# A change to a kernel

A Trainium2 kernel in raw Bass. Each change is traced through the code before it is run; then its result is given, and at the end why.

## The inputs

From the reference program:

~~~python
D_MODEL = 1024
BATCH = 1
SEQ = 512
DEPTH = 1
CHUNK = 64
Q_BLOCK = 128
HEAD_DIM = 64
H_DIFF = 4
H_FOX = 6
H_CHUNK = 6
N_PREV_CHUNKS = 8
REL_CLIP = 128
D_FF = 2816
CONV_WIDTH = 3
PLE_DIM = 256
EPS = 1e-6
NEG_INF = -1e30
W_DIFF = H_DIFF * HEAD_DIM
W_FOX = H_FOX * HEAD_DIM
W_CHUNK = H_CHUNK * HEAD_DIM
MIX_WIDTH = W_DIFF + W_FOX + W_CHUNK
IN_SIZES = (W_DIFF,) * 5 + (W_FOX,) * 3 + (H_FOX,) + (W_CHUNK,) * 3
IN_COLS = sum(IN_SIZES)
IN_SPLITS = tuple(int(c) for c in np.cumsum(IN_SIZES)[:-1])
ALIBI_SLOPES = tuple(2.0 ** (-8.0 * (h + 1) / H_DIFF) for h in range(H_DIFF))
SSD_EXPAND = 2
D_SSD = SSD_EXPAND * D_MODEL
SSD_HEADDIM = 64
SSD_HEADS = D_SSD // SSD_HEADDIM
SSD_GROUPS = 8
SSD_STATE = 128
SSD_CONV = 4
SSD_CHUNK = 128
D_XBC = D_SSD + 2 * SSD_GROUPS * SSD_STATE
POOL_WINDOWS = (2, 4, 8, 16)
POOL_GROUPS = len(POOL_WINDOWS)
D_POOL = D_MODEL
POOL_GDIM = D_POOL // POOL_GROUPS
N_BRANCHES = 2
N_EXPERTS = 64
TOP_K = 8
N_EXPERT_GROUPS = 8
def setup_inputs(seed=0):
    out = dict(first_inputs(seed))
    for name, value in second_inputs(seed + 1).items():
        if name != "x":
            out[name + "_2"] = value
    return out
def setup_inputs(seed=0):
    import zlib
    import numpy as np
    out = dict(_drawn_inputs(seed))
    spreads = {}
    factors = {'rel_bias': 3.892,
     'ln_ple': 3.96,
     'norm_mix_g_2': 6.093,
     'conv_b_2': 48.312,
     'D_skip_2': 64.0,
     'ssd_norm_g_2': 51.416,
     'pool_scale_2': 20.559,
     'final_norm_g_2': 7.783,
     'conv_b': 3.03,
     'norm_ffn_g_2': 8.0,
     'router_bias_2': 8.0}
    for name, (base, spread) in spreads.items():
        noise = np.random.default_rng([zlib.crc32(name.encode()), seed]).standard_normal(out[name].shape)
        drawn = base * np.exp(spread * noise) if base else spread * noise
        out[name] = __import__('jax').numpy.asarray(drawn.astype(out[name].dtype))
    for name, factor in factors.items():
        out[name] = (out[name] * factor).astype(out[name].dtype)
    return out
~~~

## The kernel

This version passes the check below. Parts that the changes do not touch are left out, as marked.

~~~python
import math
from contextlib import ExitStack
import concourse.bass as bass
from concourse import mybir
P = 128
T = 512
D = 1024
KD = D // P
TT = T // P
HD = 64
N_DIFF, N_FOX, N_CHUNK = 4, 6, 6
HEADS = N_DIFF + N_FOX + N_CHUNK
FF = 2816
FT = FF // P
# ... lines 15 to 21 left out
E = 64
# ... lines 23 to 27 left out
COLUMN_SIZES = [
# ... lines 29 to 32 left out
    ("norm_ffn", KD), ("router_bias", E), ("final_norm", KD),
]
SHAPE_SIZES = [("ident", P), ("ones_d", P), ("ones_g", P), ("ones_h", P), ("tri", P), ("ones", P),
# ... lines 36 to 39 left out
    at, found = 0, {}
# ... lines 41 to 56 left out
def two_blocks(nc, A, out_T, u_rows, y_rows):
# ... lines 58 to 63 left out
    with ctx:
# ... lines 65 to 67 left out
        def S(name):
            if name not in sems:
                sems[name] = ctx.enter_context(nc.semaphore(name))
            return sems[name]
# ... lines 72 to 76 left out
        hn = sb("hn", [P, KD, T])
        sq_at = nc.sbuf_base
        sq = sb("sq", [P, 4, T])
# ... lines 80 to 86 left out
        banks = [ctx.enter_context(nc.psum_tensor(f"bank{i}", [P, 512], f32)) for i in range(8)]
# ... lines 88 to 104 left out
        def col(name, i=0, n=1):
            return cols[:, COLS[name][0] + i:COLS[name][0] + i + n]
# ... lines 107 to 109 left out
        ident, ones, tri = const("ident"), const("ones"), const("tri")
# ... lines 111 to 143 left out
        def pt_slot(u):
            return sq[:, u % 8, :] if u % 8 < 4 else att["pt2"][:, u % 8 - 4, :]
# ... lines 146 to 174 left out
        ssd["th"] = sq[:, 2:4, :]
        late = lay(dtk["end"], gs=(16, T), tmp=(2, T), y_sq=(4, T))
        Y_SQ, Y_INV = late["y_sq"], sq[:, 2:4, :]
# ... lines 178 to 197 left out
        moe = lay(0, gu=(4, 2 * KD * FE), dn=(4, 2 * D))
        moe.update(lay(4 * KD * FE, ut=(TT, D), choice=(TT, TOP, E), prod=(TT, TOP, E)))
# ... lines 200 to 204 left out
        moe.update(lay(moe["end"], ssg=(2, FE), sup=(2, FE), shid=(2, FE), shT=(2, 2 * P), sc=(TT, E), ch=(TT, E), mk=(TT, E),
                       left=(TT, E), sel=(TT, E), start=(TT, E), best=(TT, E), gone=(TT, 4, EG), nb=(E,), bend=(E,),
# ... lines 207 to 210 left out
        moe["X"] = hn[:, 0:4, :].rearrange("p (a b) n -> p a (b n)", a=2)
        moe["xT"] = hn[:, 4:8, :].rearrange("p (a b) n -> p a (b n)", a=2)
        moe["y"] = moe["sy"] = sq.rearrange("p (a b) n -> p a (b n)", a=2)
# ... lines 214 to 217 left out
        PLAN_COLS, _ = places([(name, 1) for name in ("lane", "pos", "free", "pairs", "minus", "half", "back", "expert", "last",
                                                      "new", "first", "needed", "key", "fourth", "fourths", "runs")] +
                              [("bstart", E), ("junk", E), ("order", P), ("in1", TT * TOP), ("in2", TT * TOP),
                               ("in3", TT * TOP), ("at", TT * TOP)])
        def pcol(name):
            at, width = PLAN_COLS[name]
            return inv_flat[:, at:at + width]
        PLAN_ROWS, plan_rows = places([("expert", P), ("lane", P), ("free", P), ("needed", MAX_BLOCKS), ("runs", 1),
                                       ("pairs", 1)])
# ... lines 227 to 233 stand in the diff
        LAST_INV = sq[:, :, 0:P]
        u32, i32 = mybir.dt.uint32, mybir.dt.int32
        def ints(name, n, dt):
            return ctx.enter_context(nc.sbuf_tensor(name, [P, n], dt))
        gix = ints("gix", TT * 8, u32)
        eix = ints("eix", TT * TOP, u32)
# ... lines 240 to 304 left out
        for half in range(2):
# ... lines 306 to 320 left out
        for half in range(2):
# ... lines 322 to 328 left out
        for half in range(2):
# ... lines 330 to 360 left out
        for half in range(2):
# ... lines 362 to 364 left out
        for half in range(2):
            add_panel(one(A["w_out_2"], 0, KD, 512 * half, 512 * half + 512), S("product"), PRODUCTS["wo2"] + 4 * half + 4,
                      2 - half, [br_panel + 3] if half == 0 else None)
        router_panel = add_panel(one(A["w_router"], 0, KD, 0, E), S("product"), PRODUCTS["router"] + 1, 0)
# ... lines 369 to 428 left out
        def s_freed(i):
            g, j = divmod(i, 6)
# ... lines 431 to 442 left out
        for v in range(STEPS):
            pair, qt = divmod(v, TT)
# ... lines 445 to 466 left out
        def _(sp):
# ... lines 468 to 484 left out
            def run(m):
                return (sp.value_load(plan[0:1, bass.ds(m + PLAN["expert"], 1)], min_val=0, max_val=E - 1),
# ... lines 487 to 529 left out
            for tt in range(TT):
                for half, (done, value) in enumerate((("norm_out", KD * NORM_OUT["n6"]), ("half_out", 0))):
                    sp.wait_ge(S(done), value + tt + 1)
                    sp.dma_start(out_T[4 * half * P:4 * (half + 1) * P, tt * P:(tt + 1) * P].rearrange("(k p) n -> p k n", p=P),
                                 hn[:, 4 * half:4 * half + 4, tt * P:(tt + 1) * P]).then_inc(S("stored"), 16)
            sp.wait_ge(S("stored"), 16 * 2 * TT)
        @block.gpsimd
        def _(pool_eng):
# ... lines 538 to 604 left out
            pool_eng.wait_ge(S("act_made"), ACT_MADE["g2_row"])
# ... lines 606 to 668 left out
        def _(pe):
# ... lines 670 to 726 left out
            def norm_spread(name):
                pe.wait_ge(S("norm_inv"), NORMS[name] + 1)
                for tt in range(TT):
                    ins = nc.tensor.matmul(banks[NORM][:, tt * P:(tt + 1) * P], NORM_INV[:, tt:tt + 1].to_broadcast([P, P]),
                                           ident, start=True, stop=True)
# ... lines 732 to 745 left out
            for t, (kind, pn, c, width) in enumerate(Z_GROUPS[:FORGET]):
# ... lines 747 to 752 left out
                if kind == "v":
                    now = slice(c * P, (c + 1) * P)
# ... lines 755 to 767 left out
            def late_part(t, k0, k1):
                kind, pn, c, width = Z_GROUPS[t]
                high, low = z_weights(pn, "high"), z_weights(pn, "low")
                now = slice(c * P, (c + 1) * P)
# ... lines 772 to 964 left out
            pe.wait_ge(S("act_made"), ACT_MADE["dtp_done"])
            pe.wait_ge(S("dtp_sums"), 1)
            for c in range(TT):
                ins = nc.tensor.transpose(banks[6][:, 96 * c:96 * c + 96], dtk["dtp"][0:96, c * P:(c + 1) * P],
                                          ident[0:96, 0:96])
# ... lines 970 to 996 left out
            pe.wait_ge(S("act_made"), ACT_MADE["tok_done"])
# ... lines 998 to 1010 left out
            for g in range(SG):
                s = g % 2
                pe.wait_ge(S("xbc_done"), 4 * g + 4)
                for c in range(TT):
                    n = TT * g + c
                    now = slice(c * P, (c + 1) * P)
                    if n >= 1:
                        pe.wait_ge(S("xtok_done"), n)
                    for i in range(2):
                        nc.tensor.transpose(banks[2][:, i * P:(i + 1) * P], ssd["xs"][:, 2 * s + i, now], ident)
                    nc.tensor.transpose(banks[2][:, 2 * P:3 * P], ssd["B"][:, s, now], ident)\
# ... lines 1022 to 1024 left out
                    nc.tensor.matmul(banks[3][:, 0:P], ssd["B"][:, s, now], ssd["C"][:, s, now], start=True,
# ... lines 1026 to 1028 left out
                    for j in range(HPG):
                        hd = HPG * g + j
                        ins = nc.tensor.matmul(banks[4][:, j * P:(j + 1) * P],
                                               CUM_PICK[2 * SH:4 * SH, hd:hd + 1].to_broadcast([2 * SH, P]),
                                               cum_parts[2 * SH:4 * SH, now], start=True, stop=True)
# ... lines 1034 to 1041 left out
                    for j in range(HPG):
                        out = banks[5 + j // 2][HD * (j % 2):HD * (j % 2) + HD, now]
# ... lines 1044 to 1112 left out
            for half in range(2):
                pe.wait_ge(S("h_done"), 3 * KD + half + 2)
                for i in range(4):
                    k = 5 * KD + 4 * half + i
                    ins = nc.tensor.matmul(banks[1 + half][:, i * P:(i + 1) * P], mod[:, k:k + 1].to_broadcast([P, P]), ident,
                                           start=True, stop=True)
            ins.then_inc(S("pe_made"), 1)
            norm_sums("n5", ("sum", 6, 7))
            norm_spread("n5")
            panel_here(pe, router_panel)
# ... lines 1123 to 1135 stand in the diff
                    bank = banks[4 + (2 * tt + half) % 4]
                    if tt >= 2:
                        pe.wait_ge(S("ut_done"), 2 * (tt - 2) + half + 1)
                    for q in range(4):
                        ins = nc.tensor.transpose(bank[:, q * P:(q + 1) * P], hn[:, 4 * half + q, tt * P:(tt + 1) * P],
                                                  ident)
                    ins.then_inc(S("ut_ready"), 1)
            def shared_up(tt):
                if tt >= 2:
                    pe.wait_ge(S("sh_up"), tt - 1)
                product(banks[tt % 2][:, :], lambda k: hn[:, k, tt * P:(tt + 1) * P], lambda k: moe["sgu"][:, k, :],
                        KD).then_inc(S("sh_gu"), 1)
            def shared_transposes(tt):
                pe.wait_ge(S("sh_hid"), tt + 1)
                if tt == 0:
                    pe.wait_ge(S("act_made"), ACT_MADE["sc_done"])
                if tt >= 1:
                    pe.wait_ge(S("sh_hT"), tt)
                for f in range(2):
                    ins = nc.tensor.transpose(banks[2][:, f * P:(f + 1) * P],
                                              moe["shid"][:, tt % 2, f * P:(f + 1) * P], ident)
# ... lines 1157 to 1159 left out
            def shared_down(tt):
                pe.wait_ge(S("h_done"), 4 * KD)
                for half in range(2):
# ... lines 1163 to 1166 left out
                    for q in range(4):
                        nc.tensor.matmul(banks[4 + (2 * tt + half) % 4][:, q * P:(q + 1) * P],
                                         h[:, 4 * half + q, tt * P:(tt + 1) * P], ident, start=q == 0, stop=False)
# ... lines 1170 to 1176 left out
            def counts():
                pe.wait_ge(S("selected"), 1)
                sel = moe["sel"].rearrange("p t e -> p (t e)")
                nc.tensor.matmul(banks[3][:, 0:TT * E], const("before"), sel, start=True, stop=False)
                for back in range(1, TT):
                    nc.tensor.matmul(banks[3][:, back * E:TT * E], ones, sel[:, 0:(TT - back) * E], start=False,
                                     stop=back == TT - 1)
                for tt in range(TT):
                    ins = nc.tensor.matmul(banks[3][:, TT * E:(TT + 1) * E], ones, moe["sel"][:, tt, :], start=tt == 0,
# ... lines 1186 to 1190 left out
            def plan_in_rows():
# ... lines 1192 to 1195 left out
                nc.tensor.matmul(banks[3][0:1, PLAN["needed"]:PLAN["runs"]], pcol("needed"),
                                 ident.rearrange("p (i c) -> p i c", c=2)[:, :, 1], start=True, stop=True)\
                  .then_inc(S("up_through"), 1)
                nc.tensor.matmul(banks[3][0:1, PLAN["runs"]:PLAN["pairs"]], pcol("new"), ones[:, 0:1], start=True,
                                 stop=True).then_inc(S("pe_made"), 1)
# ... lines 1201 to 1229 left out
            def block_transposes(b, p, gathers, half):
                if half == 0:
                    pe.wait_ge(S(f"x_gathered{p}"), gathers * 16)
                for q in range(4):
                    c = (4 * half + q) * P
                    ins = nc.tensor.transpose(banks[half][:, q * P:(q + 1) * P], moe["X"][:, p, c:c + P], ident)
# ... lines 1236 to 1253 left out
            def hidden_transposes(b, p):
                pe.wait_ge(S("moe_hid"), b + 1)
                for f in range(2):
                    ins = nc.tensor.transpose(banks[4][:, f * P:(f + 1) * P],
                                              moe["hid"][:, p, :].rearrange("p (r f) -> p f r", f=2)[:, f, :], ident)
# ... lines 1259 to 1299 left out
        def _(act):
# ... lines 1301 to 1303 left out
            def z_high_part(pn):
                if pn < len(Z_PANELS):
# ... lines 1306 to 1308 left out
                    nc.scalar.activation(z_weights(pn, "high"), z_weights(pn, "whole"), ACT.Copy)\
                      .then_inc(S("w_high"), 1)
            def squares(name, ready, k0=0, k1=KD):
                for k in range(k0, k1):
# ... lines 1313 to 1315 left out
                    nc.scalar.activation(sq[:, k % 4, :], h[:, k, :], ACT.Square).then_inc(S("norm_sq"), 1)
# ... lines 1317 to 1322 left out
            def shifted(name, first):
                for k in range(KD):
                    act.wait_ge(S("norm_mul"), KD * (NORMS[name] - NORMS["n4"]) + k + 1)
                    nc.scalar.activation(hn[:, k, :], hn[:, k, :], ACT.Identity,
# ... lines 1327 to 1332 left out
            def rounded_tiles(name, out):
                for k in range(KD):
                    act.wait_ge(S("norm_out"), KD * NORM_OUT[name] + k + 1)
                    nc.scalar.activation(out[:, k, :], hn[:, k, :], ACT.Copy).then_inc(S("x_high"), 1)
# ... lines 1337 to 1340 left out
            nc.scalar.activation(LAM_EXP, LAM_DOT, ACT.Exp).then_inc(S("act_made"), 1)
# ... lines 1342 to 1350 left out
            for t, (kind, pn, c, width) in enumerate(Z_GROUPS[:FORGET]):
# ... lines 1352 to 1355 left out
                if kind == "qk":
                    if j >= 4:
                        act.wait_ge(S("qk_sum"), j - 3)
                    nc.scalar.activation(sq[:, j % 4, :], bank[:, :], ACT.Square).then_inc(S("qk_sq"), 1)
# ... lines 1360 to 1364 left out
                nc.scalar.activation(att["V"][:, c, v0:v0 + width], bank[:, 0:width], ACT.Copy)\
# ... lines 1366 to 1369 left out
            nc.scalar.activation(fgt["x"][0:N_FOX, :], banks[FORGET_BANK][0:N_FOX, :], ACT.Identity,
                                 bias=col("fgate")[0:N_FOX, :]).then_inc(S("v_done"), 1)
# ... lines 1372 to 1378 left out
            nc.scalar.activation(fgt["l"][0:N_FOX, :], fgt["l"][0:N_FOX, :], ACT.Ln, bias=1.0)\
              .then_inc(S("act_made"), 1)
            def late_v_copied(v):
# ... lines 1382 to 1384 left out
                nc.scalar.activation(att["V"][:, c, v0:v0 + width], banks[LATE_V_BANK][:, 0:width], ACT.Copy)\
# ... lines 1386 to 1393 left out
            def transposed(u):
# ... lines 1395 to 1400 left out
                nc.scalar.activation(pt_slot(u)[:, 0:W], banks[4 + u % 2][:, 0:W], ACT.Copy).then_inc(S("pt_done"), 1)
            def heads_out(pair):
                act.wait_ge(S("o_ready"), TT * pair + TT)
                nc.scalar.activation(hn[:, pair, :], banks[6 + pair % 2][:, :], ACT.Copy).then_inc(S("o_done"), 1)
# ... lines 1405 to 1411 left out
            def round_heads(pair):
                act.wait_ge(*((S("qk_done"), N_QK + pair + 1) if pair < N_DIFF // 2 else (S("o_done"), pair + 1)))
                nc.scalar.activation(wo_x_high[:, pair, :], hn[:, pair, :], ACT.Copy).then_inc(S("x_high"), 1)
            for v in range(STEPS + 4):
# ... lines 1416 to 1430 left out
                if v == 11:
                    act.wait_ge(S("o_done"), N_DIFF // 2)
                    for i in range(2):
                        nc.scalar.activation(inv[:, i, :], hn[:, i, :], ACT.Square).then_inc(S("qk_sq"), 1)
# ... lines 1435 to 1440 left out
            def high_part(pair):
# ... lines 1442 to 1444 left out
                nc.scalar.activation(up_high(pair), up_columns(pair, slot(up_panels[pair // 2], 512)), ACT.Copy)\
# ... lines 1446 to 1456 left out
            nc.scalar.activation(C_ACT, col("c", 0, KD), ACT.Silu).then_inc(S("act_made"), 1)
# ... lines 1458 to 1463 left out
            for p in range(FT):
                for part in range(2):
# ... lines 1466 to 1469 left out
                    ch = FT * part + p
                    nc.scalar.activation(ffn["cv"][:, i % 6, :], banks[i % 6][:, :], ACT.Identity,
                                         scale=col("conv_w", 2 * 2 * FT + ch), bias=col("conv_b", ch))\
# ... lines 1473 to 1477 left out
            def unit_high(j):
# ... lines 1479 to 1481 left out
                nc.scalar.activation(unit_weights(j, "high"), unit_weights(j, "whole"), ACT.Copy)\
                  .then_inc(S("w_high"), 1)
            def hidden_parts(k0, k1):
                for k in range(k0, k1):
                    act.wait_ge(S("hid_done"), FT)
                    nc.scalar.activation(hidden_high(k), ffn["hid"][:, k, :], ACT.Copy).then_inc(S("hid_high"), 1)
# ... lines 1488 to 1501 left out
            for t in range(KD):
# ... lines 1503 to 1507 left out
                nc.scalar.activation(ple["gt"][:, t % 2, :], banks[2 * (t % 3)][:, :], ACT.Sigmoid)\
# ... lines 1509 to 1512 left out
            def in2_high_part(u):
# ... lines 1514 to 1516 left out
                nc.scalar.activation(in2_part(u, "high"), in2_part(u, "whole"), ACT.Copy).then_inc(S("w_high"), 1)
# ... lines 1518 to 1520 left out
            for k in range(KD):
                act.wait_ge(S("norm_mul"), KD if k == KD - 1 else k + 1)
                nc.scalar.activation(in2_x[k][:, :], hn[:, k, :], ACT.Identity, bias=mod[:, k:k + 1]).then_inc(S("x_high"), 1)
            nc.scalar.activation(EXP_A, col("A_log")[0:SH, :], ACT.Exp).then_inc(S("act_made"), 1)
            act.wait_ge(S("product"), PRODUCTS["x"] + 1)
            nc.scalar.activation(pool["raw"][0:SH, :], banks[0][0:SH, :], ACT.Identity,
                                 bias=col("dt_bias")[0:SH, :]).then_inc(S("x_copied"), 1)
# ... lines 1528 to 1533 left out
            nc.scalar.activation(pool["ab"][0:SH, :], pool["l"][0:SH, :], ACT.Ln, bias=1.0)\
              .then_inc(S("act_made"), 1)
            act.wait_ge(S("pads"), 2)
            for i in range(1, 9):
# ... lines 1538 to 1540 left out
                nc.scalar.activation(pool["x"][:, (i - 1) % 2, PAD:PAD + T], banks[i % 6][:, :], ACT.Copy)\
# ... lines 1542 to 1545 left out
            nc.scalar.activation(dtk["dtp"][2 * SH:3 * SH, :], pool["a"][0:SH, :], ACT.Exp, scale=-1.0)\
              .then_inc(S("act_made"), 1)
            act.wait_ge(S("pe_made"), PE_MADE["tok_ready"])
            act.wait_ge(S("dtp_sums"), 3)
            nc.scalar.activation(cum_parts[2 * SH:3 * SH, :], cum_high[0:SH, :].bitcast(f32), ACT.Copy)
            nc.scalar.activation(dtk["tok"], banks[6][:, 0:TT * 96].rearrange("p (c n) -> p c n", n=96),
                                 ACT.Copy).then_inc(S("act_made"), 1)
            for t in range(KD):
                act.wait_ge(S("product"), PRODUCTS["pool"] + t + 1)
                act.wait_ge(S("product"), PRODUCTS["pool"] + 2 * (t // 2) + 2)
                nc.scalar.activation(mix["pooled"][:, t, :], banks[t % 6][:, :], ACT.Copy,
                                     scale=col("pool_scale", t)).then_inc(S("pool_out"), 1)
# ... lines 1558 to 1565 left out
            def read_tile(i):
                g, j = divmod(i, 6)
# ... lines 1568 to 1579 left out
                ch = {0: 2 * g, 1: 2 * g + 1, 2: 16 + g, 3: 24 + g}[j]
                buf = {0: ssd["xs"][:, 2 * s, :], 1: ssd["xs"][:, 2 * s + 1, :], 2: ssd["B"][:, s, :],
                       3: ssd["C"][:, s, :]}[j]
                nc.scalar.activation(buf, banks[i % 2][:, :], ACT.Identity, scale=col("conv_w2", 3 * 32 + ch),
                                     bias=col("conv_b2", ch)).then_inc(S("s_tap3"), 1)
# ... lines 1585 to 1589 left out
            def copy_gate(t, bank):
                act.wait_ge(S("product"), PRODUCTS["gates"] + t + 1)
                nc.scalar.activation(gate_tile(t), banks[bank][:, :], ACT.Copy).then_inc(S("gs_copied"), 1)
# ... lines 1593 to 1597 left out
            for g in range(SG):
                for c in range(TT):
# ... lines 1600 to 1604 left out
                    nc.scalar.activation(ssd["xtok"][:, n % 2, :], banks[2][:, 0:3 * P], ACT.Copy)\
# ... lines 1606 to 1623 left out
            def br_high_part(k):
# ... lines 1625 to 1629 left out
                nc.scalar.activation(br_weights(k, "high"), br_weights(k, "whole"), ACT.Copy).then_inc(S("w_high"), 1)
            def yn_high_part(k):
# ... lines 1632 to 1636 left out
                nc.scalar.activation(yn_high_tile(k), mix["yn"][:, k, :], ACT.Copy).then_inc(S("y_high"), 1)
# ... lines 1638 to 1657 left out
            for k in range(2, 16):
                yn_high_part(k)
                br_high_part(k)
                if 4 <= k < 4 + KD:
                    act.wait_ge(S("yn_done"), 2 * SG)
                    nc.scalar.activation(pooled_high_tile(k - 4), mix["pooled"][:, k - 4, :], ACT.Copy)\
                      .then_inc(S("pooled_high"), 1)
                if k < 10:
                    for t in (2 * k - 4, 2 * k - 3):
                        act.wait_ge(S("gs_copied"), t + 1)
                        nc.scalar.activation(gate_tile(t), gate_tile(t), ACT.Sigmoid).then_inc(S("gs_done"), 1)
# ... lines 1669 to 1674 left out
            for k in range(KD):
                act.wait_ge(S("mixed"), KD + 2 * k + 2)
                nc.scalar.activation(mixed_high[:, k, :], hn[:, k, :], ACT.Copy).then_inc(S("x_high"), 1)
            after_wo2 = lambda k: (S("h_done"), 3 * KD + k + 1)
            high_weights("wo2", 2, S("product"), PRODUCTS["wo2"] + 2)
            squares("n5", after_wo2, 0, 2)
            high_weights("wo2", 3, S("product"), PRODUCTS["wo2"] + 4)
            squares("n5", after_wo2, 2)
            act.wait_ge(S("pe_made"), PE_MADE["g2_spread"])
            nc.scalar.activation(moe["g2"][:, 0:512], banks[1][:, :], ACT.Copy)
# ... lines 1685 to 1691 stand in the diff
                    columns = moe["ut"][:, tt, :].rearrange("p (k r) -> p k r", k=KD)
                    nc.scalar.activation(columns[:, :, HD * half:HD * half + HD],
                                         banks[4 + (2 * tt + half) % 4][:, :].rearrange("p (r k) -> p k r", k=KD),
                                         ACT.Copy).then_inc(S("ut_done"), 1)
                act.wait_ge(S("ut_done"), 2 * tt + 2)
                act.dma_start(u_rows[tt * P:(tt + 1) * P, :], moe["ut"][:, tt, :]).then_inc(S("u_stored"), 16)
            row_tiles(0)
            act.wait_ge(S("ch_done"), 1)
            nc.scalar.activation(moe["sc"], banks[2][:, 0:TT * E].rearrange("p (t e) -> p t e", e=E), ACT.Copy)\
              .then_inc(S("act_made"), 1)
            for tt in range(1, TT):
                row_tiles(tt)
            def shared_gate(tt):
                act.wait_ge(S("sh_gu"), tt + 1)
                if tt >= 2:
                    act.wait_ge(S("sh_hid"), tt - 1)
                nc.scalar.activation(moe["ssg"][:, tt % 2, :], banks[tt % 2][:, 0:FE], ACT.Silu)
                nc.scalar.activation(moe["sup"][:, tt % 2, :], banks[tt % 2][:, FE:2 * FE], ACT.Copy)\
                  .then_inc(S("sh_up"), 1)
            def shared_hidden(tt):
# ... lines 1712 to 1714 left out
                nc.scalar.activation(moe["shT"][:, tt % 2, :], banks[2][:, 0:2 * P], ACT.Copy).then_inc(S("sh_hT"), 1)
            def shared_out(tt):
                if tt >= 2:
                    act.wait_ge(S(f"shared_stored{tt % 2}"), 16)
                for half in range(2):
                    act.wait_ge(S("sh_y"), 2 * tt + half + 1)
                    nc.scalar.activation(moe["sy"][:, tt % 2, 512 * half:512 * half + 512],
                                         banks[4 + (2 * tt + half) % 4][:, :], ACT.Copy).then_inc(S("y_copied"), 1)
# ... lines 1723 to 1736 left out
            def block_rows(b, p):
                for half in range(2):
                    act.wait_ge(S("moe_tr"), b * 2 + (half + 1))
                    nc.scalar.activation(moe["xT"][:, p, 512 * half:512 * half + 512], banks[half][:, :], ACT.Copy)\
# ... lines 1741 to 1756 left out
            nc.scalar.activation(RECIP[:, 0:TT], EPS_COLUMN.to_broadcast([P, TT]), ACT.Sqrt)
            def last_half(tt):
                act.wait_ge(S("acc_T"), 2 * tt + 2)
                for q in range(4):
                    ins = nc.scalar.activation(hn[:, 4 + q, tt * P:(tt + 1) * P], banks[2 * tt + 1][:, q * P:(q + 1) * P],
                                               ACT.Copy, scale=col("final_norm", 4 + q))
# ... lines 1763 to 1774 left out
        def _(dve):
# ... lines 1776 to 1785 left out
            def apply_norm(name, gain, done):
# ... lines 1787 to 1789 left out
                for k in range(KD):
                    nc.vector.scalar_tensor_tensor(hn[:, k, :], h[:, k, :], gain(k), banks[NORM][:, :], ALU.mult,
                                                   ALU.mult).then_inc(S("norm_" + done), 1)
            def low_parts(high, first):
                for k in range(KD):
                    dve.wait_ge(S("x_high"), first + k + 1)
                    nc.vector.tensor_tensor(x_low[:, k, :], hn[:, k, :], high[:, k, :].bitcast(f32), ALU.subtract)\
                      .then_inc(S("x_low"), 1)
            def add_squares(name, k):
# ... lines 1799 to 1801 left out
                nc.vector.tensor_tensor(SQ_SUM, sq[:, 0, :] if k == 1 else SQ_SUM, sq[:, k % 4, :], ALU.add)\
                  .then_inc(S("norm_added"), 1)
            dve.wait_ge(S("cols_in"), 16)
            nc.vector.tensor_scalar(col("conv_w2", 0, 5 * 32), col("conv_w2", 0, 5 * 32), 0.5, None, ALU.mult)\
              .then_inc(S("prepared"), 1)
            for i in range(2):
                nc.vector.tensor_tensor_reduce(out=inv[:, 1, 64 * i:64 * i + 64], in0=col("lam", 128 * i, 64),
                                               in1=col("lam", 128 * i + 64, 64), scale=1.0, scalar=0.0,
                                               op0=ALU.mult, op1=ALU.add, accum_out=LAM_DOT[:, i:i + 1])\
                  .then_inc(S("prepared"), 1)
            nc.vector.tensor_scalar(SUBLN, col("subln"), 1.0 - LAM_INIT, None, ALU.mult).then_inc(S("prepared"), 1)
            for k in range(1, KD):
                add_squares("n1", k)
            apply_norm("n1", lambda k: col("ln_mix", k), "out")
            low_parts(z_x_high, 0)
            dve.wait_ge(S("act_made"), ACT_MADE["lam_exp"])
# ... lines 1818 to 1830 left out
            for t, (kind, *_) in enumerate(Z_GROUPS[:FORGET]):
                if kind == "qk":
# ... lines 1833 to 1835 left out
                    nc.vector.scalar_tensor_tensor(att["qk"][:, j, :], banks[t % 6][:, :],
                                                   col("qk_gain", QK_GAIN[j]), inv[:, j % 2, :], ALU.mult,
                                                   ALU.mult).then_inc(S("qk_done"), 1)
                    j += 1
            def forget_sums():
                dve.wait_ge(S("act_made"), ACT_MADE["fg_ln"])
                x, l = fgt["x"][0:N_FOX, :], fgt["l"][0:N_FOX, :]
                step(nc.vector.scalar_tensor_tensor(x, x, 0.0, l, ALU.min, ALU.subtract))
                step(nc.vector.tensor_tensor_scan(l, ones[0:N_FOX, 0:1].to_broadcast([N_FOX, T]), x, 0.0, ALU.mult,
# ... lines 1845 to 1883 left out
            def sub_normed(i):
                dve.wait_ge(S("qk_sum"), N_QK + i + 2)
                nc.vector.scalar_tensor_tensor(hn[:, i, :], hn[:, i, :], SUBLN, banks[SUB_BANK][:, :], ALU.mult, ALU.mult)\
                  .then_inc(S("qk_done"), 1)
            def heads_low(pair):
                dve.wait_ge(S("x_high"), KD + pair + 1)
                nc.vector.tensor_tensor(x_low[:, pair, :], hn[:, pair, :], wo_x_high[:, pair, :].bitcast(f32), ALU.subtract)\
# ... lines 1891 to 1921 left out
            apply_norm("n2", lambda k: col("ln_ffn", k), "out")
# ... lines 1923 to 1937 left out
            dve.wait_ge(S("act_made"), ACT_MADE["c_act"])
            for i in range(2 * FT):
                p, part = divmod(i, 2)
                ch = FT * part + p
                cv, u = ffn["cv"][:, i % 6, :], banks[i % 6]
                dve.wait_ge(S("tap2"), i + 1)
                for back in (1, 2):
                    nc.vector.scalar_tensor_tensor(cv[:, back:T], u[:, 0:T - back],
                                                   col("conv_w", (2 - back) * 2 * FT + ch), cv[:, back:T],
# ... lines 1947 to 1960 left out
            for half in range(2):
# ... lines 1962 to 1968 left out
                if half == 0:
                    dve.wait_ge(S("ada_columns"), 2 * N_ADA)
                    nc.vector.tensor_tensor(mod[:, :], banks[NORM][:, 0:N_ADA * KD], col("b_ada", 0, N_ADA * KD),
                                            ALU.add).then_inc(S("mod_done"), 1)
            apply_norm("n3", lambda k: col("ln_ple", k), "out")
# ... lines 1974 to 1990 left out
            modulated("n4", col("norm_mix", 0, KD), KD)
            for k in range(KD):
                dve.wait_ge(S("x_high"), 4 * KD + k + 1)
                nc.vector.scalar_tensor_tensor(x_low[:, k, :], hn[:, k, :], mod[:, k:k + 1], in2_x[k][:, :].bitcast(f32),
                                               ALU.add, ALU.subtract).then_inc(S("x_low"), 1)
            dve.wait_ge(S("act_made"), ACT_MADE["dt_ln"])
            dve.wait_ge(S("act_made"), ACT_MADE["expA"])
# ... lines 1998 to 2000 left out
            for c in range(TT):
                now = slice(c * P, (c + 1) * P)
                counted_step(nc.vector.tensor_tensor_scan(sums[:, now], ones[0:SH, :], pool["a"][0:SH, now], 0.0,
                                                          ALU.mult, ALU.add))
            steps_done()
            for c in range(TT):
                now = slice(c * P, (c + 1) * P)
                nc.vector.tensor_scalar(pool["a"][0:SH, now], sums[:, now], sums[:, (c + 1) * P - 1:(c + 1) * P],
# ... lines 2009 to 2011 left out
            nc.vector.tensor_tensor(CUM_PICK[2 * SH:4 * SH, :], ident[2 * SH:4 * SH, 2 * SH:3 * SH],
                                    ident[2 * SH:4 * SH, 3 * SH:4 * SH], ALU.add).then_inc(S("dtp_sums"), 1)
# ... lines 2014 to 2042 left out
            def read_tile(i):
                nonlocal taps
                g, j = divmod(i, 6)
# ... lines 2046 to 2054 left out
                ch = {0: 2 * g, 1: 2 * g + 1, 2: 16 + g, 3: 24 + g}[j]
# ... lines 2056 to 2058 left out
                for back in (1, 2, 3):
                    nc.vector.scalar_tensor_tensor(buf[:, back:T], banks[i % 2][:, 0:T - back],
                                                   col("conv_w2", (3 - back) * 32 + ch), buf[:, back:T], ALU.mult,
# ... lines 2062 to 2069 left out
            dve.wait_ge(S("act_made"), ACT_MADE["tok_done"])
            for i in range(6):
                read_tile(i)
            for g in range(SG):
                s = g % 2
                for c in range(TT):
                    n = TT * g + c
                    b = n % 2
                    now = slice(c * P, (c + 1) * P)
                    per_head = lambda first: dtk["tok"][:, c, first + HPG * g:first + HPG * g + HPG]\
                        .unsqueeze(2).to_broadcast([P, HPG, HD])
# ... lines 2081 to 2099 left out
                    nc.vector.tensor_tensor(heads(ssd["CE"][:, b, :], P), heads(ssd["Ex"][:, b, :], P),
                                            ssd["C"][:, s, now].unsqueeze(1).to_broadcast([P, HPG, P]), ALU.mult)\
# ... lines 2102 to 2104 left out
                    nc.vector.tensor_tensor(heads(ssd["L"][:, b, :], P), heads(ssd["L"][:, b, :], P),
                                            ssd["CB"][:, b, :].unsqueeze(1).to_broadcast([P, HPG, P]), ALU.mult)\
# ... lines 2107 to 2112 left out
                    if c < TT - 1:
                        k = 3 * g + c
                        if c > 0:
                            dve.wait_ge(S("state_done"), k)
                            nc.vector.tensor_tensor(heads(ssd["carry"], HD), heads(ssd["state"], HD),
                                                    heads(ssd["Ex"][:, b, :], P)[:, :, P - 1:P]
                                                    .to_broadcast([P, HPG, HD]), ALU.mult)\
# ... lines 2120 to 2128 left out
                for i in range(2):
                    y = mix["yn"][:, 2 * g + i, :]
                    nc.vector.scalar_tensor_tensor(y, ssd["xs"][:, 2 * s + i, :], col("D_skip", 2 * g + i),
# ... lines 2132 to 2141 left out
            for g in range(SG):
# ... lines 2143 to 2148 left out
                for i in range(2):
                    y = mix["yn"][:, 2 * g + i, :]
                    nc.vector.scalar_tensor_tensor(y, y, col("ssd_norm", 2 * g + i), Y_INV[:, g % 2, :], ALU.mult,
# ... lines 2152 to 2154 left out
            for t in range(KD):
                dve.wait_ge(S("product"), PRODUCTS["ssd_out"] + 15 + t + 1)
                dve.wait_ge(S("gs_done"), t + 1)
                nc.vector.tensor_tensor(hn[:, t, :], banks[t][:, :], gate_tile(t), ALU.mult)\
                  .then_inc(S("mixed"), 1)
            for t in range(KD):
# ... lines 2161 to 2165 left out
                nc.vector.tensor_tensor(hn[:, t, :], hn[:, t, :], late["tmp"][:, t % 2, :], ALU.add)\
# ... lines 2167 to 2174 left out
            modulated("n5", col("norm_ffn", 0, KD), 4 * KD)
            iota = const("iota")
            groups = lambda ap: ap.rearrange("p t (g e) -> p (t g) e", e=E // EG)
            over = lambda ap: ap.rearrange("p t g -> p (t g)").unsqueeze(2).to_broadcast([P, TT * EG, E // EG])
            flat = lambda ap: ap.rearrange("p t e -> p (t e)")
            ch, mk, best, gsum, gm, gneg = (moe[name] for name in ("ch", "mk", "best", "gsum", "gm", "gneg"))
            counted_step(nc.vector.tensor_scalar(moe["shift"][:, 0:1], const("row"), float(HALF_ROWS), float(Y_ROWS), ALU.is_ge,
                                                 ALU.mult))
            step(nc.vector.tensor_copy(place_i[:, 0:1], const("row")))
            counted_step(nc.vector.tensor_scalar(slot_i[:, 0:1], place_i[:, 0:1], 3, None, ALU.bitwise_and))
            counted_step(nc.vector.tensor_scalar(slot_i[:, 1:2], place_i[:, 0:1], 2, None, ALU.arith_shift_right))
            step(nc.vector.tensor_scalar(slot_i[:, 2:3], place_i[:, 0:1], 1, None, ALU.arith_shift_right))
            step(nc.vector.tensor_copy(inv_flat[:, PLAN_COLS["lane"][0]:PLAN_COLS["lane"][0] + 3], slot_i[:, 0:3]))
            step(nc.vector.tensor_scalar(pcol("free"), pcol("free"), 1.0, None, ALU.add))
            dve.wait_ge(S("pe_made"), PE_MADE["sc_ready"])
            nc.vector.tensor_tensor(ch, banks[2][:, 0:TT * E].rearrange("p (t e) -> p t e", e=E),
                                    col("router_bias", 0, E).unsqueeze(1).to_broadcast([P, TT, E]), ALU.add)\
              .then_inc(S("ch_done"), 1)
            dve.wait_ge(S("ch_done"), 1)
            for tt in range(TT):
                for g in range(EG):
                    counted_step(nc.vector.max(best[:, tt, 8 * g:8 * g + 8], ch[:, tt, 8 * g:8 * g + 8]))
            steps_done()
            step(nc.vector.tensor_tensor(flat(gsum), groups(best)[:, :, 0], groups(best)[:, :, 1], ALU.add))
            for tt in range(TT):
                counted_step(nc.vector.max(moe["gtop"][:, tt, :], gsum[:, tt, :]))
            steps_done()
# ... lines 2202 to 2205 left out
            step(nc.vector.tensor_tensor(moe["gone"], moe["gf"][:, :, 0:4].unsqueeze(3).to_broadcast([P, TT, 4, EG]),
                                         iota[:, 0:EG].unsqueeze(1).unsqueeze(1).to_broadcast([P, TT, 4, EG]),
# ... lines 2208 to 2210 left out
            step(nc.vector.tensor_tensor(groups(mk), groups(ch), over(gm), ALU.mult))
# ... lines 2212 to 2224 left out
            step(nc.vector.tensor_tensor(choice, moe["ef"].unsqueeze(3).to_broadcast([P, TT, TOP, E]),
                                         iota[:, 0:E].unsqueeze(1).unsqueeze(1).to_broadcast([P, TT, TOP, E]),
                                         ALU.is_equal))
            dve.wait_ge(S("pe_made"), PE_MADE["counted"])
            count = banks[3][:, TT * E:(TT + 1) * E]
# ... lines 2230 to 2232 left out
            step(nc.vector.tensor_tensor_scan(moe["bend"], ones[:, 0:E], moe["nb"], 0.0, ALU.mult, ALU.add))
            step(nc.vector.tensor_tensor(pcol("bstart"), moe["bend"], moe["nb"], ALU.subtract))
            step(nc.vector.scalar_tensor_tensor(moe["start"], pcol("bstart").unsqueeze(1).to_broadcast([P, TT, E]),
                                                float(HALF_ROWS), banks[3][:, 0:TT * E].rearrange("p (t e) -> p t e", e=E),
                                                ALU.mult, ALU.add))
            step(nc.vector.tensor_scalar(pcol("pairs"), moe["bend"][:, E - 1:E], -1.0, None, ALU.add))
# ... lines 2239 to 2242 left out
            step(nc.vector.scalar_tensor_tensor(pcol("half"), pcol("lane"), pcol("fourth"), pcol("pos"), ALU.mult, ALU.add))
# ... lines 2244 to 2247 left out
            for name in ("expert", "last"):
                step(nc.vector.tensor_scalar(pcol(name), pcol(name), float(E - 1), None, ALU.min))
# ... lines 2250 to 2255 left out
            step(nc.vector.tensor_copy(pcol("runs"), banks[3][:, 0:1]))
# ... lines 2257 to 2259 left out
            step(nc.vector.tensor_tensor(prod, choice, moe["start"].unsqueeze(2).to_broadcast([P, TT, TOP, E]), ALU.mult))
# ... lines 2261 to 2265 left out
            dve.wait_ge(S("act_made"), ACT_MADE["sc_done"])
            step(nc.vector.tensor_tensor(prod, choice, moe["sc"].unsqueeze(2).to_broadcast([P, TT, TOP, E]), ALU.mult))
# ... lines 2268 to 2271 left out
            step(nc.vector.scalar_tensor_tensor(wk, wk, ROUTED_SCALE, moe["wsum"].unsqueeze(2).to_broadcast([P, TT, TOP]),
# ... lines 2273 to 2276 left out
            counted_step(nc.vector.tensor_copy(pcol("at"), block_i[:, :]))
# ... lines 2278 to 2281 left out
                step(nc.vector.tensor_scalar(pcol(f"in{j}"), pcol("at"), pcol("fourths"), None, ALU.is_ge))
# ... lines 2283 to 2286 left out
            step(nc.vector.scalar_tensor_tensor(blk, pcol("at"), 2.0, blk, ALU.mult, ALU.add))
            step(nc.vector.tensor_tensor(in1, in1, in2, ALU.subtract))
            step(nc.vector.scalar_tensor_tensor(spot, in1, float(HALF_ROWS), spot, ALU.mult, ALU.add))
            step(nc.vector.scalar_tensor_tensor(moe["val"], moe["spot"], -1.0,
                                                const("tokens").unsqueeze(2).to_broadcast([P, TT, TOP]), ALU.mult,
# ... lines 2292 to 2294 left out
            for tt in range(TT):
                if tt >= 2:
                    dve.wait_ge(S("table_part"), tt - 1)
                by_block = lambda ap: ap[:, tt, :].unsqueeze(2).to_broadcast([P, TOP, MAX_BLOCKS])
                tokens_part, weights_part = (moe["OHb"][:, tt % 2, :, j * MAX_BLOCKS:(j + 1) * MAX_BLOCKS] for j in range(2))
                counted_step(nc.vector.tensor_tensor(moe["OHs"][:, tt % 2, :, :],
                                                     moe["spot"][:, tt, :].unsqueeze(2).to_broadcast([P, TOP, P]),
                                                     iota.unsqueeze(1).to_broadcast([P, TOP, P]), ALU.is_equal))
                step(nc.vector.tensor_tensor(tokens_part, by_block(moe["blk"]),
                                             iota[:, 0:MAX_BLOCKS].unsqueeze(1).to_broadcast([P, TOP, MAX_BLOCKS]),
# ... lines 2305 to 2349 left out
            def last_h(tt):
                dve.wait_ge(S(f"panel_in_slot{tt}"), counted[tt] + 32)
                nc.vector.tensor_tensor(acc[0][:, tt, :], acc[0][:, tt, :], acc[1][:, tt, :], ALU.add).then_inc(S("h_done"), 1)
            def last_inverse(tt):
                dve.wait_ge(S("norm_root"), NORMS["n6"] + tt + 1)
                step(nc.vector.reciprocal(RECIP[:, tt:tt + 1], RECIP[:, tt:tt + 1]))
                nc.vector.tensor_scalar(LAST_INV[:, tt, :], ident, RECIP[:, tt:tt + 1], None, ALU.mult)\
                  .then_inc(S("norm_inv"), 1)
            def last_out(tt):
                dve.wait_ge(S("acc_T"), 2 * tt + 1)
                nc.vector.tensor_tensor(hn[:, 0:4, tt * P:(tt + 1) * P], banks[2 * tt].rearrange("p (k n) -> p k n", n=P),
# ... lines 2361 to 2373 stand in the diff
    key = np.arange(T)[None, :] - (T - P)
    parts = {
        "ident": (p == j) * 1.0,
        "ones_d": np.full((P, P), 1.0 / D),
        "ones_g": np.full((P, P), 1.0 / 256),
        "ones_h": (p // HD == j // HD) / float(HD),
# ... lines 2380 to 2394 left out
def kernel(**inputs):
# ... lines 2396 to 2409 left out
    columns = {
# ... lines 2411 to 2420 left out
        "router_bias": everywhere(x["router_bias_2"]), "final_norm": tiles(x["final_norm_g_2"]),
# ... lines 2422 to 2447 left out
~~~

## The check

Each version is built for the chip and then run in the instruction-level simulator with its race detector on. The run must end, and the outputs must be finite and agree with the reference within bounds. A version can fail by a data race, a semaphore race, a deadlock, NaN or inf, wrong values, a read of memory that it has not written, or a refusal by the build. The simulator fills memory that was never written with NaN and refuses most reads of bytes that still belong to an earlier tile.

## Change 1, to the kernel above

~~~diff
--- before.py
+++ after.py
@@ -227,7 +227,7 @@
         PLAN = {name: first for name, (first, _) in PLAN_ROWS.items()}
         assert PLAN["pairs"] < 512
         plan = shp[:, SHAPES["dist"][0]:SHAPES["dist"][0] + plan_rows].bitcast(mybir.dt.int32)
-        SCORES_T = sq[0:E, 0, :]
+        SCORES_T = sq[:, 0, 0:T // 2]
         acc = [lay(n * TT * D, acc=(TT, D))["acc"] for n in range(2)]
         moe.update(lay(late["end"] + 2 * KD * P, g2=(D,)))
         LAST_SUM = ROW_SUM[:, 0:TT]
@@ -1123,13 +1123,17 @@
             w = slot(router_panel, E)
             for k in range(KD):
                 normed("n5", k)
-                ins = nc.tensor.matmul(banks[0][0:E, :], w[:, k, :], hn[:, k, :], start=k == 0, stop=k == KD - 1)
+                for half in range(2):
+                    ins = nc.tensor.matmul(banks[0][E * half:E * half + E, 0:T // 2], w[:, k, :],
+                                           hn[:, k, T // 2 * half:T // 2 * (half + 1)], start=k == 0, stop=k == KD - 1)
             ins.then_inc(S("product"), 1)
             def score_transposes():
                 pe.wait_ge(S("act_made"), ACT_MADE["scores"])
                 for tt in range(TT):
-                    ins = nc.tensor.transpose(banks[2][:, tt * E:(tt + 1) * E], SCORES_T[:, tt * P:(tt + 1) * P],
-                                              ident[0:E, 0:E])
+                    half, q = divmod(tt, TT // 2)
+                    now = slice(E * half, E * half + E)
+                    ins = nc.tensor.transpose(banks[2][:, tt * E:(tt + 1) * E], SCORES_T[now, q * P:(q + 1) * P],
+                                              ident[now, now])
                 ins.then_inc(S("pe_made"), 1)
             def row_transposes(tt):
                 for half in range(2):
@@ -1685,7 +1689,7 @@
             nc.scalar.activation(moe["g2"][:, 512:D], banks[2][:, :], ACT.Copy).then_inc(S("act_made"), 1)
             shifted("n5", 3 * KD)
             act.wait_ge(S("product"), PRODUCTS["router"] + 1)
-            nc.scalar.activation(SCORES_T, banks[0][0:E, :], ACT.Sigmoid).then_inc(S("act_made"), 1)
+            nc.scalar.activation(SCORES_T, banks[0][:, 0:T // 2], ACT.Sigmoid).then_inc(S("act_made"), 1)
             def row_tiles(tt):
                 for half in range(2):
                     act.wait_ge(S("ut_ready"), 2 * tt + half + 1)
@@ -2361,13 +2365,14 @@
                                         col("final_norm", 0, 4).unsqueeze(2).to_broadcast([P, 4, P]), ALU.mult)\
                   .then_inc(S("norm_out"), 1)
             last_h(0)
+            last_h(1)
             last_inverse(0)
             for tt in range(TT):
-                if tt + 1 < TT:
-                    last_h(tt + 1)
-                last_out(tt)
+                if tt + 2 < TT:
+                    last_h(tt + 2)
                 if tt + 1 < TT:
                     last_inverse(tt + 1)
+                last_out(tt)
 def shape_constants(np):
     p = np.arange(P)[:, None]
     j = np.arange(P)[None, :]
~~~

### Trace

1. The diff, hunk by hunk.
 - `SCORES_T`: from `sq[0:E, 0, :]` (64 partitions × 512) to `sq[:, 0, 0:T // 2]` (128 × 256).
 - Router product: from one matmul per k into `banks[0][0:64, :]` to two per k, into `banks[0][0:64, 0:256]` and `banks[0][64:128, 0:256]`. There is still one `product` increment.
 - `score_transposes`: tt 0 and 1 read partitions 0:64, tt 2 and 3 read 64:128, each with a diagonal block of `ident`. All write `banks[2]`, columns 64·tt to 64·tt+64.
 - ACT sigmoid: reads `banks[0][:, 0:256]` and writes the new `SCORES_T`.
 - DVE tail: `last_h` runs two ahead, and `last_inverse(tt + 1)` moves before `last_out(tt)`. This touches `h_done`, `norm_root`, `norm_inv`, `acc_T`, `norm_out`, `RECIP`, `LAST_INV`, `acc` and `hn`.

2. Router matmul shapes. `w[:, k, :]` is 128×64, and `hn[:, k, 256*half:256*(half+1)]` is 128×256. The output is 64×256 fp32, 1 KiB per partition in one bank. The output start partitions 0 and 64 are legal column-tile positions, and the passing loop already writes `banks[5 + j // 2][HD * (j % 2):HD * (j % 2) + HD, now]`. The operand shapes close.

3. Do the two open groups destroy each other's sums? At k=0, half 0 starts with `start=True` on quadrants 0 and 1. Half 1 then starts on quadrants 2 and 3 of the same bank. The Trainium skill's PSUM page states that the clear covers the 2 KiB bank only on the quadrants written, and that groups in different quadrants are independent. At k=3 both run with start False and add onto set bits. At k=7 both stop. Half 0 never touches quadrant 2 or 3, so both sums survive. Both matmuls use all 128 rows, so they are not different row tiles.

4. Is the product increment enough for ACT? `ins` is the k=7, half=1 matmul. Matmuls complete in program order, so the half=0 sum is complete too. ACT waits for `PRODUCTS["router"] + 1`, an unchanged count. It reads 128×256, all of it written, and the former columns 256:512 are no longer read.

5. Who used partitions 64:128 of `sq[:, 0, :]` before? The squares of n5 wrote `sq[:, k % 4, :]` and the DVE summed them. The norm sums, the norm multiply, the shift of `hn` and the router product all follow those reads, and the sigmoid waits for that product. The next printed writer is `moe["sy"][:, 0, 0:512]`, behind `act.wait_ge(S("sh_y"), ...)`. The DVE needs `sc_ready` before selection, and the transposes raise `pe_made` themselves. The exact PE call order around `shared_down` is left out. The old and new reads sit at the same point of it, and the new ones add only partitions that `sy` covered already.

6. Layout of the scores. Token 300 is half 1, column 44, so it lies in `SCORES_T[64:128, 44]`. In the transposes tt=2 gives `divmod(2, 2) = (1, 0)`: partitions 64:128, columns 0:128, which are tokens 256 to 383. tt=3 takes tokens 384 to 511. tt=1 takes partitions 0:64, columns 128:256, tokens 128 to 255. The mapping is right. `ident[64:128, 64:128]` is a 64×64 identity on the same partitions as the data, so values and operands agree.

7. Which array rows do these transposes occupy, and what orders their PSUM writes? For tt=0 and 1 the contraction has 64 rows from partition 0. For tt=2 and 3 it has 64 rows from partition 64. The row tile follows the SBUF start partition, so these are row tiles 0 and 64. Every output is 128 partitions of `banks[2]`:
   - tt=0: columns 0:64
   - tt=1: columns 64:128
   - tt=2: columns 128:192
   - tt=3: columns 192:256
   
   The loop body has no wait between tt=1 and tt=2, and the only increment follows the loop. Formerly all four came from rows 0:64, a single row tile.

8. Is queue order enough across that switch? The Trainium skill's TensorE page says that matmuls on distinct row groups run concurrently, starting about 4 ns apart, although they start and end in program order. Its PSUM page says that different row tiles may not access one PSUM bank at the same time, that software must synchronise them, and that two such writes into one bank × quadrant raise the collision at 4 or more fp32 columns. Here there are 64 columns, all four quadrants and one bank. Disjoint columns do not help. The tt=1 and tt=2 pair is therefore an unordered bank conflict.

9. Could another instruction separate the pair? The printed loop is whole: `divmod`, `slice`, `transpose`. The first wait, `ACT_MADE["scores"]`, stands before tt=0. Nothing full-height lies between. The suspicion stays open as a fault; how strictly the simulator models row tiles is not printed.

10. Tail, unrolled.
   - Old: h0, inv0, h1, out0, inv1, h2, out1, inv2, h3, out2, inv3, out3.
   - New: h0, h1, inv0, h2, inv1, out0, h3, inv2, out1, inv3, out2, out3.
   
   Each of `last_h`, `last_inverse` and `last_out` keeps its own ascending order, so each semaphore value means the same tile.

11. Can the tail deadlock? `last_inverse(1)` waits for `NORMS["n6"] + 2` before out0. If ACT runs `last_half(0)` before root 1, it needs `acc_T` 2, which needs the PE and `norm_inv` of tile 0, already issued. `banks[2 * tt]` and `banks[2 * tt + 1]` are distinct for each tt, so no bank reuse makes tile 1's transposes wait on out0. The ACT and PE tail orders are left out, but no printed wait closes a cycle. `last_h(2)` needs only its own slot's DMA count.

12. Tail memory. `last_inverse(tt)` writes `sq[:, tt, 0:128]` and `RECIP` column tt, disjoint for each tile. Any store from `moe["y"]` in `sq` must precede the loads that `last_h(0)` already waits for. `last_out(tt)` writes `hn` later than before relative to its inputs, and the stores wait for `norm_out` plus tt + 1. No new overlap appears.

13. Weighing. The router accumulation, sigmoid, token mapping and tail reordering close. What remains is `score_transposes`: row tile 0 (tt=1) and row tile 64 (tt=2) write bank 2 in the same quadrants back to back with no wait, a bank conflict by the stated rule. The forecast is a PSUM bank conflict there. The main doubt is whether the check detects one between two instructions of one engine; if it does not, the values are right and the version passes.

Verdict before the run: it fails with a data race (chance of passing: 40 in 100).

### Result

The version failed with a data race.

~~~text
PsumBankConflict: PSUM bank conflict (core 0): PE WRITE(bank2) and the earlier PE WRITE(bank2) both use PSUM bank 2, partitions 0-31, and nothing orders them: the earlier instruction is PE instruction #6458 and engine PE is only synchronized with PE instructions through #6448. PSUM collision: two Tensor Engine matmuls from different row tiles (stationary operands at SBUF partitions 0 and 64, tiling mode 64x128) write the same PSUM bank quadrant (partitions 0-127 and 0-127) without ordering. The PE array runs different row tiles of one tiling mode concurrently; on trn2 this is NRT error 1004 (PSUM_COLLISION) at 4 or more fp32 columns per matmul and silently wrong sums at 1-2 columns.
Prior Instruction I-8912 :  PE Matmult out=[dt.float32@bank2_set+64:[[512, 128], [1, 64]]] in=[dt.float32@shp_set:[[2631, 64], [1, 64]], dt.float32@sq_set+128:[[2048, 64], [1, 128]]] start_tensor_calc=True stop_tensor_calc=True is_transpose=True tile_size=(64, 128) tile_position=(0, 0) 
Current Instruction I-8913 :  PE Matmult out=[dt.float32@bank2_set+128:[[512, 128], [1, 64]]] in=[dt.float32@shp_set+168448:[[2631, 64], [1, 64]], dt.float32@sq_set+131072:[[2048, 64], [1, 128]]] start_tensor_calc=True stop_tensor_calc=True is_transpose=True tile_size=(64, 128) tile_position=(64, 0) 
~~~

## Trying a fix

Steps 7 and 8 found it. I-8912 is the tt=1 transpose (columns 64:128, row tile 0), I-8913 the tt=2 one (columns 128:192, row tile 64), both in bank 2. A PE wait on tt=1's own completion must separate them; a new semaphore leaves `PE_MADE` intact.

~~~diff
--- before.py
+++ after.py
@@ -1133,6 +1133,10 @@
                     half, q = divmod(tt, TT // 2)
                     now = slice(E * half, E * half + E)
+                    if tt == TT // 2:
+                        pe.wait_ge(S("score_half"), 1)
                     ins = nc.tensor.transpose(banks[2][:, tt * E:(tt + 1) * E], SCORES_T[now, q * P:(q + 1) * P],
                                               ident[now, now])
+                    if tt == TT // 2 - 1:
+                        ins.then_inc(S("score_half"), 1)
                 ins.then_inc(S("pe_made"), 1)
             def row_transposes(tt):
~~~

The tt=1 transpose raises `score_half` on completion, and PE completes in order, so the wait before tt=2 covers tt=0 as well. The increment is issued before the wait, so no deadlock arises, and `pe_made` keeps its counts. The cost is one new semaphore. The remaining risk is the reordered tail, which the first fault may have hidden: its ACT and PE orders are left out, but no printed wait closes a cycle. Chance of passing: 87 in 100.

The patched version passed the check.

The run confirms that the wait on `score_half` orders the two row tiles, and that no other fault stops the version in the simulator; the patched version was not run on a chip. The patch cures the fault. It keeps every hunk of the change and gives up only the overlap between the `tt=1` and `tt=2` transposes. The router and tail hunks passed along with the repair; neither was tested alone.

## Why change 1 failed

The Trainium skill's PSUM page decides the case: different row tiles may not write one bank × quadrant at the same time, and software must order them. Before the change all four transposes read `SCORES_T` from partition 0, so a single row tile protected them. A chip would be harmed too: the page reports error 1004 at 4 or more fp32 columns per matmul, and here there are 64.

The trace in hindsight. The forecast was right. Steps 7 and 8 decided it, and both hold. The doubt in steps 9 and 13 about whether the check sees a conflict between two PE instructions is settled: it does. The router's two column-half groups (step 3) and the tail reordering (steps 10 to 12) stand unchanged in the patched version, which passed; that speaks for them in the simulator only. Steps 5, 11 and 12 rested partly on left-out lines: the PE call order, the ACT and PE tail order, and the stores before the loads.

To carry over. When a change moves the SBUF start partition of a PE operand that has fewer than 128 rows, work out each matmul's or transpose's row tile. Check whether two different row tiles of one tiling mode write the same PSUM bank and quadrant with no wait between them that covers the earlier write's completion. Disjoint columns do not make such a pair safe.
